# A change to a kernel

A Trainium2 kernel in raw Bass. Each change is traced through the code before it is run; then its result is given, and at the end why.

## The inputs

From the reference program:

~~~python
D_MODEL = 1024
BATCH = 1
SEQ = 256
DEPTH = 2
DEC_BATCH = 8
DEC_SEQ = 1
PAST_LEN = 1024
PAGE_SIZE = 128
HEAD_DIM = 128
ROPE_THETA = 500000.0
EPS = 1e-6
QBLK = 128
NEG = -1e30
N_EVEN = (DEPTH + 1) // 2
N_ODD = DEPTH // 2
A_HEADS = 4
A_QK_DIM = HEAD_DIM // 2
A_WIDTH = A_HEADS * HEAD_DIM
B_HEADS = 4
B_WIDTH = B_HEADS * HEAD_DIM
IDX_HEADS = 4
IDX_DIM = 64
IDX_TOPK = 256
C_HEADS = 4
C_WIDTH = C_HEADS * HEAD_DIM
CMP_BLK = 32
CMP_STRIDE = 16
CMP_HIDDEN = 256
SEL_BLK = 64
N_SEL = 16
C_WINDOW = 512
FORCE_BONUS = 1e4
D_PAIRS = ((128, 1), (512, 4), (2048, 16))
D_HEADS = 4
D_WIDTH = D_HEADS * HEAD_DIM
EVEN_SPLITS = (A_WIDTH, A_WIDTH, A_WIDTH, A_WIDTH, B_WIDTH, HEAD_DIM, HEAD_DIM, B_WIDTH, IDX_HEADS * IDX_DIM, IDX_DIM, IDX_HEADS)
E_EVEN = sum(EVEN_SPLITS)
ODD_SPLITS = (C_WIDTH, HEAD_DIM, HEAD_DIM, HEAD_DIM, HEAD_DIM, HEAD_DIM, HEAD_DIM, 3 * C_HEADS, C_WIDTH) + (D_WIDTH,) * (3 * len(D_PAIRS)) + (D_WIDTH,)
E_ODD = sum(ODD_SPLITS)
~~~

The reference program's inputs, by name, type and shape:

~~~text
x_prompt: float32 [1, 256, 1024]
x_sample: float32 [8, 1, 1024]
cache_a_k: float32 [1, 80, 128, 4, 2, 64]
cache_a_v: float32 [1, 80, 128, 4, 128]
cache_b_k: float32 [1, 80, 128, 128]
cache_b_v: float32 [1, 80, 128, 128]
cache_b_idx: float32 [1, 80, 128, 64]
cache_c_cmp_k: float32 [1, 80, 128, 128]
cache_c_cmp_v: float32 [1, 80, 128, 128]
cache_c_sel_k: float32 [1, 80, 128, 128]
cache_c_sel_v: float32 [1, 80, 128, 128]
state_c_win_k: float32 [1, 8, 512, 128]
state_c_win_v: float32 [1, 8, 512, 128]
state_d_k0: float32 [1, 8, 128, 4, 128]
state_d_v0: float32 [1, 8, 128, 4, 128]
state_d_k1: float32 [1, 8, 512, 4, 128]
state_d_v1: float32 [1, 8, 512, 4, 128]
state_d_k2: float32 [1, 8, 1024, 4, 128]
state_d_v2: float32 [1, 8, 1024, 4, 128]
page_table: int32 [8, 8]
pre_norm: float32 [2, 1024]
post_norm: float32 [2, 1024]
w_in_even: float32 [1, 1024, 3652]
w_out_even: float32 [1, 1024, 1024]
diff_lambda: float32 [1, 4, 64]
w_in_odd: float32 [1, 1024, 6924]
w_out_odd: float32 [1, 1024, 1024]
cmp_pos: float32 [1, 2, 32, 128]
cmp_w1: float32 [1, 2, 32, 128, 256]
cmp_w2: float32 [1, 2, 256, 128]
~~~

## The kernel

This version passes the check below. Parts that the changes do not touch are left out, as marked.

~~~python
import math
from contextlib import ExitStack
import numpy as np
import concourse.bass as bass
from concourse import mybir
F32 = mybir.dt.float32
I32 = mybir.dt.int32
ALU = mybir.AluOpType
ACT = mybir.ActivationFunctionType
AX = mybir.AxisListType
D = 1024
KT = D // 128
HD = 128
H = 4
NB = 8
# ... lines 16 to 45 left out
    at = 0
# ... lines 47 to 58 left out
        at, n = CONST[name]
# ... lines 60 to 114 left out
    at = 1804
    for g in range(3):
        for kind in "qk":
# ... lines 118 to 134 left out
TILES = dict(idx=8, b=8, c=8, w=4)
PER_VALUES = dict(b=2, c=2, w=4)
# ... lines 137 to 154 left out
def even_order():
# ... lines 156 to 158 left out
    def product():
        b, half = products.pop(0)
        return [("score_a", b, half)] + ([("bcast", b + 1)] if half and 0 < b < NB - 1 else [])
    lead = {gap: product() for gap in range(6, 16)}
    inside = {0: ("turn_x", 0, 1), 1: ("turn_x", 0, 2)}
    gaps = {0: [("xn", 0, 1), ("index",)],
            1: [("decode_rows", 0, 0), ("lam",), ("pos",)],
            2: [("cache", 0, 0), ("cache", 0, 1)],
            3: [("cache", 0, 2), ("cache", 0, 3), ("query", "idx"), ("queries_turn", "a")],
            4: [("bcast", 0), ("bcast", 1), ("own", "idx"), ("cache", 0, 4), keys[0], ("cache", 0, 5)],
# ... lines 169 to 212 left out
    values = [("a_values", b, half) for b in range(NB) for half in range(2)]
    for b in range(NB):
# ... lines 215 to 302 left out
        at = self.made % self.banks
        assert at + k <= self.banks
        self.made += k
        self.filling = self.view[:, at * 512:(at + k) * 512]
        return max(0, self.made - self.banks)
    def arrive(self, k=1):
        at = self.read % self.banks
# ... lines 310 to 312 left out
def ap(view, *dims, at=0):
    return bass.AP(view.tensor, view.offset + at, [list(view.ap[0])] + [list(d) for d in dims])
def build(nc, ins, outs):
    ctx = ExitStack()
    with ctx:
# ... lines 318 to 320 left out
        def sem(name):
            if name not in sems:
                sems[name] = ctx.enter_context(nc.semaphore(name))
            return sems[name]
# ... lines 325 to 336 left out
        NW = sb("NW", [128, D])
        PD = sb("PD", [128, 2048])
        QD = sb("QD", [128, NB, 32])
        KN = sb("KN", [128, 8])
        QB = sb("QB", [128, H, 8])
# ... lines 342 to 345 left out
        kcT = KC[:, 0:512].rearrange("p (b c) -> p b c", b=NB)
        VC = KC[0:64, 512:1536].rearrange("p (b d) -> p b d", b=NB)
# ... lines 348 to 351 left out
        KTs = NW[:, :].rearrange("p (a b) -> p a b", a=4)
        SRC = SA[0:32, 128:192]
        kept_blocks = PD[0:8, 1024:2048]
        NWP = flat[0:8, 2048:3072]
        wT = C("normw")
        SM = sb("SM", [128, 2, 768])
        SRA = SM[:, :, :].rearrange("p a c -> p (a c)")[0:64, 0:1040]
        HR = [SM[:, 0, 0:512], PD[:, 0:512]]
        HS = PD[0:8, 512:1024]
        kept_keys = SM[:, :, :].rearrange("p a c -> p (a c)")[0:8, 512:1536]
        PT = sb("PT", [128, 768])
        GS = sb("GS", [8, 512])
        BM = sb("BM", [128, 384])
        masks = [BM[:, 0:128], BM[:, 128:384]]
        kcTp = sb("kcTp", [128, 16])
        VCp = sb("VCp", [16, HD])
        posT = sb("posT", [128, 64])
        W2 = sb("W2", [128, 2, 2, HD])
        bias1 = sb("bias1", [128, 2, 2])
# ... lines 371 to 378 left out
        table = sb("table", [8, NB], I32)
        tablef = sb("tablef", [8, NB])
        index = sb("index", [128, NB], I32)
        index2 = sb("index2", [128, 2, NB], I32)
        psum = ctx.enter_context(nc.psum_tensor("psum", [128, 8 * 512], F32))
        T = Ring(sem("T_full"), sem("T_free"), psum[:, 0:1024], 2)
        S = Ring(sem("S_full"), sem("S_free"), psum[:, 1024:2048], 2)
        P = Ring(sem("P_full"), sem("P_free"), psum[:, 2048:3072], 2)
        O = Ring(sem("O_full"), sem("O_free"), psum[:, 3072:3584], 1)
        DB = Ring(sem("D_full"), sem("D_free"), psum[:, 3584:4096], 1)
        own_bank = dict(idx=DB, b=DB, c=O, w=O)
# ... lines 390 to 422 left out
        def weights(name, parts, at=None):
# ... lines 424 to 460 left out
        def rows_of(event):
# ... lines 462 to 466 left out
            if kind == "keys" and a[1] < TILES[a[0]]:
                half, j = a[1] // 4, a[1] // 2 % 2
                if a[0] == "idx":
                    return [(f"idxk{half}", halves(ins["cache_b_idx"], half, range(NB), 256))]
# ... lines 471 to 527 left out
        def count(s, by=1):
            level[s.name] = level.get(s.name, 0) + by
            latest[:] = [s, level[s.name]]
            return level[s.name]
# ... lines 532 to 551 left out
        sc = HD ** -0.5
        for h in range(H):
# ... lines 554 to 683 left out
        def _(pe):
            mm = nc.tensor.matmul
            turned, used = {}, [0]
            def tr(out, in_):
                n = in_.shape[0]
                return nc.tensor.transpose(out, in_, C("ident", n)[:, 0:n])
# ... lines 690 to 696 left out
            def pos():
                pe.wait_ge(sem("extra_in"), 48)
                pe.wait_ge(T.free, T.claim())
                tr(T.filling[:, 0:64], posr).then_inc(T.full, 1)
# ... lines 701 to 723 left out
            def open_rows(l, i, t):
# ... lines 725 to 728 left out
                for k in range(KT // 2):
                    mm(P.filling[:, 0:n], xT[:, k, t * 128:(t + 1) * 128], w[:, k * n:(k + 1) * n],
                       start=k == 0, stop=False)
                begun["rows"] = KT // 2
            def prompt_rows(t, w, n):
# ... lines 734 to 738 left out
                for k in range(first, KT):
                    last = mm(out[:, 0:n], xT[:, k, t * 128:(t + 1) * 128], w[:, k * n:(k + 1) * n],
                              start=k == 0, stop=k == KT - 1)
                last.then_inc(P.full, 1)
            def decode_rows_of(w, n):
# ... lines 744 to 746 left out
                for k in range(KT):
                    for g in range(4):
                        last = mm(out[32 * g:32 * g + 8, 0:q], xTs[:, k, :], w[:, k * n + g * q:k * n + (g + 1) * q],
# ... lines 750 to 767 left out
            def cache(kv, b):
# ... lines 769 to 771 left out
                for rq in range(2):
                    pe.wait_ge(T.free, T.claim())
                    tp = T.filling
                    for j in range(4):
                        c = b % 2 * 1024 + (rq * 4 + j) * 128
                        last = tr(tp[:, j * 128:(j + 1) * 128], slot[:, c:c + 128])
# ... lines 778 to 781 left out
            def compress(kv, r):
# ... lines 783 to 793 left out
                for h in range(2):
                    last = mm(out[:, h * 512:(h + 1) * 512],
# ... lines 796 to 804 left out
            def second(kv, j):
# ... lines 806 to 809 left out
                for b in range(4 * j, 4 * j + 4):
                    for h in range(2):
                        last = mm(out[0:NC_S, (b % 4) * HD:(b % 4 + 1) * HD],
# ... lines 813 to 815 left out
            def kc_turn():
                pe.wait_ge(sem("kc_roped"), due("pe", "kc_roped"))
                for half in range(2):
                    pe.wait_ge(T.free, T.claim())
                    tp = T.filling
                    for j in range(4):
                        b = half * 4 + j
                        last = tr(tp[:, j * 128:j * 128 + NC_S], kc_rows[0:NC_S, b * HD:(b + 1) * HD])
                    last.then_inc(T.full, 1)
            def do_prep(l, k):
# ... lines 826 to 830 left out
                for j, (t, _, c, w) in enumerate(p["blocks"]):
                    last = tr(tp[0:w, j * 128:(j + 1) * 128], zt[l][t][:, c:c + w])
                last.then_inc(T.full, 1)
                turned["prep", p["n"]] = T.made
            def scores(n):
# ... lines 836 to 842 left out
                for c, q, k in u["scores"]:
                    last = mm(out[:, c:c + k.shape[-1]], q, k, start=True, stop=True)
# ... lines 845 to 850 left out
            def probs(n):
# ... lines 852 to 855 left out
                for i0 in range(0, len(blocks), 4):
                    pe.wait_ge(T.free, T.claim())
                    tp = T.filling
                    for j, (m, k) in enumerate(blocks[i0:i0 + 4]):
                        c = m * u["nk"] + k * u["kw"]
                        last = tr(tp[0:u["kw"], j * 128:(j + 1) * 128], SM[:, n % 2, c:c + u["kw"]])
# ... lines 862 to 864 left out
            def output(n):
# ... lines 866 to 871 left out
                for m in range(u["pmaps"]):
                    for k in range(u["kt"]):
                        i = m * u["kt"] + k
                        last = mm(out[:, m * HD:(m + 1) * HD], PT[0:u["kw"], i * 128:(i + 1) * 128],
# ... lines 876 to 878 left out
            def index_turn():
# ... lines 880 to 882 left out
                for j in (0, 1):
                    pe.wait_ge(T.free, T.claim())
                    tp = T.filling
                    for i in range(4):
                        h, t = 2 * j + i // 2, i % 2
                        last = tr(tp[0:64, i * 128:(i + 1) * 128], z[t][:, ZE["qi"] + 64 * h:ZE["qi"] + 64 * h + 64])
# ... lines 889 to 891 left out
                for t in (0, 1):
                    last = tr(tp[0:64, t * 128:(t + 1) * 128], z[t][:, ZE["ki"]:ZE["ki"] + 64])
                last.then_inc(T.full, 1)
                turned["index"] = T.made
            def index_scores():
                pe.wait_ge(T.free, turned["index"])
                for t in (0, 1):
                    nk = 128 * (t + 1)
                    for j in (0, 1):
                        pe.wait_ge(S.free, S.claim())
                        out = S.filling
                        for i in (0, 1):
                            last = mm(out[:, i * nk:(i + 1) * nk],
# ... lines 905 to 908 left out
            query_of = dict(idx=(ZE["qi"], 64, ZE["ki"], "qi"), b=(ZE["qb"], HD, ZE["kb"], "kb"),
                            c=(ZO["qc"], HD, None, "qc"))
            key_of = dict(c="ksel", w="kwin")
            value_of = dict(b=(0, ZE["vb"], 2), c=(1, ZO["vsel"], 1), w=(1, ZO["vwin"], 2))
            def query(kind):
                q, w, k, name = query_of[kind]
                zs = zt[1 if kind == "c" else 0][2]
                roped(name, 2)
# ... lines 917 to 923 stand in the diff
                turned["query"] = T.made
                turned["key", kind] = T.made
            def key(kind):
                roped(key_of[kind], 2)
                k = ZO[key_of[kind]]
                pe.wait_ge(T.free, T.claim())
                tp = T.filling
                tr(tp[0:HD, 0:8], zt[1][2][0:8, k:k + HD]).then_inc(T.full, 1)
                turned["key", kind] = T.made
            def own(kind):
                w = 64 if kind == "idx" else HD
# ... lines 935 to 937 left out
                for b in range(NB):
                    g = 32 * (b % 4)
                    last = mm(bank.filling[g:g + 32, 0:8], QD[0:w, b, :], KN[0:w, :], start=b < 4, stop=b >= 4)
                last.then_inc(bank.full, 1)
                mark(("own_used", kind), bank.full, bank.made)
            def head_weights():
                pe.wait_ge(O.free, O.claim())
                mm(O.filling[:, 0:4], C("e128", 8), zt[0][2][0:8, ZE["wi"]:ZE["wi"] + 4], start=True, stop=True)\
                    .then_inc(O.full, 1)
            def keys(kind, s):
                w = 64 if kind == "idx" else HD
                if s >= 1:
                    half, j, pair = (s - 1) // 4, (s - 1) // 2 % 2, (s - 1) % 2
                    if (s - 1) % 4 == 0:
                        pe.wait_ge(DB.free, DB.claim())
                        if kind == "c":
                            if half == 0:
                                pe.wait_ge(sem("block_mask"), 1)
# ... lines 956 to 962 stand in the diff
                        last.then_inc(DB.full, 1)
                        mark(("keys_used", kind, s - 1), DB.full, DB.made)
                    else:
                        last.then_inc(sem("keys_used"), 1)
                        used[0] += 1
                        mark(("keys_used", kind, s - 1), sem("keys_used"), used[0])
                if s < TILES[kind]:
                    half, j, pair = s // 4, s // 2 % 2, s % 2
                    name = f"idxk{half}" if kind == "idx" else f"{kind}k{half}_{j}"
# ... lines 972 to 983 stand in the diff
                        release(name, T.full, T.made)
            def index_sum(part):
                pe.wait_ge(sem("relu_rows"), 1)
                pe.wait_ge(DB.free, DB.claim())
                n = 512 if part < 2 else 1
                mm(DB.filling[0:8, 0:n], small[:, 16:24], IR[:, part * 512:part * 512 + n],
                   start=True, stop=True).then_inc(DB.full, 1)
            def own_mask():
                pe.wait_ge(sem("kept"), 1)
                pe.wait_ge(O.free, O.claim())
                mm(O.filling[:, 0:1], C("e128", 8), small[0:8, 50:51], start=True, stop=True).then_inc(O.full, 1)
            def mask_keys(half):
                pe.wait_ge(sem("kept"), 1)
                pe.wait_ge(O.free, O.claim())
                mm(O.filling[:, :], C("e128", 8), kept_keys[:, half * 512:(half + 1) * 512],
                   start=True, stop=True).then_inc(O.full, 1)
            def dec_new_T(rows, n):
                pe.wait_ge(T.free, T.claim())
                tp = T.filling
                for g in range(n):
                    last = tr(tp[0:8, g * rows:(g + 1) * rows], PN[0:rows, g, :])
                last.then_inc(T.full, 1)
            def turn(kind):
                sr = SR[0] if kind == "b" else SR[1]
                pe.wait_ge(sem("dec_probs"), due("pe", "dec_probs"))
                for r in range(TILES[kind]):
# ... lines 1010 to 1012 left out
                    last = tr(tp[:, r % 4 * 128:r % 4 * 128 + 128], sr[:, r * 128:(r + 1) * 128])
# ... lines 1014 to 1017 left out
            def values(kind, s):
                tiles, per = TILES[kind], PER_VALUES[kind]
                l, v, i = value_of[kind]
                if s == 0:
# ... lines 1022 to 1024 left out
                    mm(DB.filling[0:32, 0:HD], PNT[0:8, 0, 0:32], zt[l][2][0:8, v:v + HD], start=True, stop=False)
# ... lines 1026 to 1029 left out
                for b in range(per * s, per * s + per):
                    for r in range(tiles):
                        c = ((b % per) * tiles + r) * HD
                        g = 32 * (r % 4)
                        last = mm(out[g:g + 32, 0:HD], PD[:, r * 256 + b * 32:r * 256 + b * 32 + 32],
                                  slot[:, c:c + HD], start=b == 0 and 0 < r < 4,
                                  stop=b == NB - 1 and r >= tiles - 4)
                if b == NB - 1:
# ... lines 1038 to 1043 left out
            def spread(kind):
                pe.wait_ge(sem("dec_head"), due("pe", "dec_head"))
                pe.wait_ge(O.free, O.claim())
                mm(O.filling[0:8, :], C("bm32"), HR[0 if kind in "ab" else 1], start=True, stop=True).then_inc(O.full, 1)
            def queries_turn(g):
# ... lines 1049 to 1052 left out
                for h in range(H):
                    last = tr(T.filling[:, h * 8:h * 8 + 8], z[0:8, q + 128 * h:q + 128 * h + 128])
                last.then_inc(T.full, 1)
                turned["queries"], turned["group"] = T.made, g
            def on_all_rows(bank, b):
                pe.wait_ge(T.free, turned["queries"])
                pe.wait_ge(bank.free, bank.claim())
                for h in range(H):
                    last = tr(bank.filling[:, h * 128:(h + 1) * 128], ap(QB[:, h, b:b + 1], [0, 128]))
# ... lines 1062 to 1065 left out
            def own_a():
                pe.wait_ge(sem("own_a"), 1)
                pe.wait_ge(DB.free, DB.claim())
                mm(DB.filling[0:64, 0:8], C("e64", 8), small[0:8, 32:40], start=True, stop=True).then_inc(DB.full, 1)
            def a_scores(half):
                pe.wait_ge(sem("scored"), n_products)
                pe.wait_ge(DB.free, DB.claim())
                for j in range(4):
                    r = half * 4 + j
                    last = tr(DB.filling[0:64, j * 128:(j + 1) * 128], SA[:, r * 64:(r + 1) * 64])
                last.then_inc(DB.full, 1)
            def a_turn():
# ... lines 1078 to 1080 left out
                for r in range(ROWS):
                    last = tr(tp[:, r * 64:(r + 1) * 64], SRA[:, r * 128:(r + 1) * 128])
                last.then_inc(T.full, 1)
                dec_new_T(64, 1)
            def a_values(b, half):
                if b + half == 0:
                    pe.wait_ge(sem("pd_pairs"), 1)
                    pe.wait_ge(S.free, S.claim(2))
                    mm(S.filling[0:32, 0:512], PNT[0:8, 1, 0:32], zt[0][2][0:8, ZE["va"]:ZE["va"] + 512],
# ... lines 1090 to 1093 left out
                for j in range(4):
                    r, g = half * 4 + j, 32 * j
                    last = mm(S.filling[g:g + 32, 0:512], PD[:, r * 256 + b * 32:r * 256 + b * 32 + 32],
                              slot[:, j * 512:(j + 1) * 512], start=b + half == 0 and j > 0,
                              stop=b == NB - 1 and half == 1)
                if b == NB - 1 and half == 1:
# ... lines 1100 to 1104 left out
            def fold_in():
# ... lines 1106 to 1108 left out
                for j in range(4):
                    c = ZO["kcr"] if j < 2 else ZO["vcr"]
                    last = tr(tp[:, j * 128:(j + 1) * 128], zt[1][j % 2][:, c:c + 128])
                last.then_inc(T.full, 1)
                turned["fold"] = T.made
            def fold(kv, half):
# ... lines 1115 to 1117 left out
                for r in range(16 * half, 16 * half + 16):
# ... lines 1119 to 1124 left out
                    last = mm(out[g:g + NC_P, 0:CH], ap(QK[:, 5, at:at + 1], [CS, NC_P]),
# ... lines 1126 to 1131 left out
            def hidden(kv):
# ... lines 1133 to 1135 left out
                for h in range(2):
                    last = mm(out[:, h * 16:h * 16 + NC_P], PT[:, 512 + h * 128:512 + (h + 1) * 128],
                              C("fold")[:, 0:NC_P], start=True, stop=True)
                last.then_inc(T.full, 1)
            def second_prompt(kv):
                pe.wait_ge(sem("gelu"), due("pe", "gelu"))
                pe.wait_ge(O.free, O.claim())
                for h in range(2):
                    last = mm(O.filling[0:NC_P, 0:HD], BM[:, h * 16:h * 16 + NC_P], W2[:, kv, h, :],
                              start=h == 0, stop=h == 1)
                last.then_inc(O.full, 1)
            def key_prompt():
                pe.wait_ge(sem("kcp_roped"), 1)
                pe.wait_ge(T.free, T.claim())
                tr(T.filling[:, 0:NC_P], BM[0:NC_P, 128:256]).then_inc(T.full, 1)
                turned["key_prompt"] = T.made
            def cmp_scores():
# ... lines 1153 to 1155 left out
                for b in range(NB):
                    last = mm(out[0:32, 0:NC_S], QD[:, b, :], kcT[:, b, 0:NC_S], start=b == 0, stop=b == NB - 1)
                last.then_inc(DB.full, 1)
            def cmp_turn():
                pe.wait_ge(sem("dec_probs"), due("pe", "dec_probs"))
                pe.wait_ge(T.free, T.claim())
                tr(T.filling[0:NC_S, 0:32], SRC[:, 0:NC_S]).then_inc(T.full, 1)
            def cmp_values():
                pe.wait_ge(sem("imp_in"), 1)
                pe.wait_ge(O.free, O.claim())
                mm(O.filling[0:8, 0:NSEL], small[0:NC_S, 24:32], C("overlap", NC_S), start=True, stop=True)\
# ... lines 1167 to 1170 left out
                for b in range(NB):
                    g = 32 * (b % 4)
                    last = mm(out[g:g + 32, 0:HD], PD[0:NC_S, b * 32:b * 32 + 32], VC[0:NC_S, b, :],
                              start=b < 4, stop=b >= NB - 4)
# ... lines 1175 to 1178 left out
            def d_scores():
                pe.wait_ge(sem("own_d"), 1)
                pe.wait_ge(O.free, O.claim())
                mm(O.filling[0:32, 0:12], C("e32", 8), small[0:8, 32:44], start=True, stop=True).then_inc(O.full, 1)
# ... lines 1183 to 1231 left out
        def _(eng):
            act = nc.scalar.activation
            copy = nc.scalar.copy
# ... lines 1235 to 1238 left out
            act(stat[:, 43:44], stat[:, 42:43], ACT.Sqrt).then_inc(sem("act_chain"), 1)
            eng.wait_ge(sem("act_chain"), count(sem("act_chain")))
            def t_copy(dst, src):
                copy(dst, src).then_inc(T.free, 1)
                eng.wait_ge(T.free, count(T.free))
# ... lines 1244 to 1261 left out
            def to_xT(t, weight=None):
                n = TOK[t][1]
                for half in range(2):
                    tp = t_arrive()
                    if weight is not None:
                        for j in range(4):
                            k = half * 4 + j
                            signal = T.free if j == 3 else sem("act_chain")
# ... lines 1270 to 1277 left out
                    t_copy(dst, ap(tp[:, 0:1], [128, 4], [1, n]))
# ... lines 1279 to 1283 left out
            def set_end(kv):
                copy(ap(rowsT[:, 512:513], [PLANE, 16]), posT[:, kv * CB + 16:kv * CB + 32])\
                    .then_inc(sem("act_chain"), 1)
                eng.wait_ge(sem("act_chain"), count(sem("act_chain")))
            def pos():
                tp = t_arrive()
                t_copy(posT[:, :], tp[:, 0:64])
# ... lines 1291 to 1299 left out
            def copy_z(l, i, t):
# ... lines 1301 to 1312 left out
                if at:
                    signal = sem("act_chain") if w else P.free
# ... lines 1315 to 1329 left out
            def quarters(z, n, signal):
                q = n // 4
                for g in range(4):
                    s = signal if g == 3 else sem("act_chain")
                    copy(z[0:8, g * q:(g + 1) * q], P.reading[32 * g:32 * g + 8, 0:q]).then_inc(s, 1)
# ... lines 1335 to 1348 left out
            def gate(l, i):
# ... lines 1350 to 1352 left out
                quarters(z[:, c:c + n], n, sem("act_chain"))
                if level.get("gate_tanh_s"):
                    eng.wait_ge(sem("gate_used"), level["gate_tanh_s"])
                for g in range(at // 128, 4):
                    s = sem("gate_tanh_s") if g == 3 else sem("act_chain")
                    act(GS[:, g * 128 - at:g * 128 - at + 128], P.reading[32 * g:32 * g + 8, 0:128], ACT.Tanh, scale=0.5)\
# ... lines 1359 to 1388 left out
            def cache(kv, b):
                for rq in range(2):
                    tp = t_arrive()
                    t_copy(ap(rowsT[:, rq * 4 * PLANE + b * 64:rq * 4 * PLANE + b * 64 + 1],
                              [PLANE, 4], [8 * PLANE, 2], [1, 64]),
                           ap(tp[:, 0:1], [128, 4], [1, 2], [2, 64]))
            def compress(kv, r):
                if r == CB - 1:
                    eng.wait_ge(*marks["upper_done", kv])
                    copy(ap(rowsT[:, 511:512], [PLANE, 16]), posT[:, kv * CB:kv * CB + 16]).then_inc(sem("tail_set"), 1)
                    eng.wait_ge(sem("tail_set"), count(sem("tail_set")))
            def hidden_copy(kv, hp, step, n, out, free, banks):
                for h in range(2):
                    signal, by = (free, banks) if h else (sem("act_chain"), 1)
# ... lines 1403 to 1406 left out
            def hid_out(kv):
                eng.wait_ge(P.full, P.arrive(2))
                hp = P.reading
                copy(bias1[:, kv, :], ap(hp[:, 511:512], [512, 2])).then_inc(sem("act_chain"), 1)
                eng.wait_ge(sem("act_chain"), count(sem("act_chain")))
# ... lines 1412 to 1419 left out
            def kc_turn():
                for half in range(2):
                    tp = t_arrive()
                    t_copy(kcT[:, half * 4:half * 4 + 4, 0:NC_S], ap(tp[:, 0:1], [128, 4], [1, NC_S]))
            def do_prep(l, k):
# ... lines 1425 to 1431 left out
                t_copy(QK[0:p["rows"], p["slot"], 0:w], tp[0:p["rows"], 0:w])
            def scores(n):
# ... lines 1434 to 1436 left out
                for m in range(u["maps"]):
                    x = SM[:, n % 2, m * nk:(m + 1) * nk]
                    signal = sem("act_chain")
# ... lines 1440 to 1444 left out
            def probs(n):
                u = units[n]
                blocks = u["pmaps"] * u["kt"]
                for i0 in range(0, blocks, 4):
# ... lines 1449 to 1452 left out
                    t_copy(PT[0:u["kw"], i0 * 128:(i0 + k) * 128], tp[0:u["kw"], 0:k * 128])
            def index_turn():
                for j in range(3):
                    tp = t_arrive()
                    w = 512 if j < 2 else 256
                    t_copy(QK[0:64, 3 + j, 0:w], tp[0:64, 0:w])
            def query(kind):
                w = 64 if kind == "idx" else HD
                tp = t_arrive()
                if asked:
                    eng.wait_ge(*marks["keys_used", asked[-1], TILES[asked[-1]] - 1])
# ... lines 1464 to 1470 stand in the diff
            def key(kind):
                tp = t_arrive()
                if kind == "w":
# ... lines 1474 to 1486 stand in the diff
                    accum_out=stat[0:rows, 21:22]).then_inc(sem("dec_exp"), 1)
                eng.wait_ge(sem("dec_exp"), count(sem("dec_exp")))
            def soft(kind):
                dec_exp(128, TILES[kind] * 128 + 1, SR[0] if kind == "b" else SR[1])
            def dec_new(rows, n, s):
                tp = t_arrive()
                t_copy(PNT[:, 0:n, 0:rows], ap(tp[0:8, 0:1], [rows, n], [1, rows]))
                eng.sem_inc(sem(s), 1)
                count(sem(s))
            def turn(kind):
                eng.wait_ge(sem("pd_zero"), due("act", "pd_zero"))
                for r in range(0, TILES[kind], 4):
                    tp = t_arrive()
                    for j in (0, 1):
                        signal = T.free if j else sem("act_chain")
                        copy(ap(PD[:, r * 256 + 144 * j:r * 256 + 144 * j + 1], [256, 4], [36, 4], [1, H]),
                             ap(tp[:, 16 * j:16 * j + 1], [128, 4], [36, 4], [1, H])).then_inc(signal, 1)
                        eng.wait_ge(signal, count(signal))
            def turn_new(kind):
                tp = t_arrive()
                for j in (0, 1):
                    signal = T.free if j else sem("act_chain")
                    copy(ap(PNT[:, 0, 16 * j:16 * j + 1], [4, 4], [1, H]), ap(tp[0:8, 16 * j:16 * j + 1], [36, 4], [1, H]))\
# ... lines 1510 to 1513 left out
            def queries_turn(g):
# ... lines 1515 to 1517 left out
                t_copy(QB[:, :, :], ap(tp[:, 0:1], [8, H], [1, 8]))
            def bcast(b):
# ... lines 1520 to 1522 left out
                t_copy(queries[b % 2], tp[:, :])
# ... lines 1524 to 1527 left out
            def a_turn():
                tp = t_arrive()
                t_copy(SA[:, :], tp[:, :])
# ... lines 1531 to 1536 left out
            def fold_in():
                tp = t_arrive()
                eng.wait_ge(*marks["qk", kb[1]])
                t_copy(QK[:, 5, :], tp[:, :])
            def hidden(kv):
# ... lines 1542 to 1544 left out
                for h in range(2):
                    x = BM[:, 32 + 16 * h:32 + 16 * h + NC_P]
                    signal = sem("gelu_tanh") if h else sem("act_chain")
                    act(x, x, ACT.Tanh, scale=GELU_C).then_inc(signal, 1)
                    eng.wait_ge(signal, count(signal))
            def key_prompt():
                tp = t_arrive()
                t_copy(kcTp[:, 0:NC_P], tp[:, 0:NC_P])
            def cmp_scores():
                dec_exp(32, NC_S, SRC)
            def cmp_turn():
                tp = t_arrive()
                eng.wait_ge(sem("pd_zero"), due("act", "pd_zero"))
                copy(ap(PD[0:NC_S, 0:1], [36, NB], [1, H]), ap(tp[0:NC_S, 0:1], [4, NB], [1, H]))\
                    .then_inc(sem("act_chain"), 1)
                eng.wait_ge(sem("act_chain"), count(sem("act_chain")))
                t_copy(SA[0:NC_S, 96:128], tp[0:NC_S, 0:32])
# ... lines 1562 to 1567 left out
            def d_turn():
                tp = t_arrive()
                eng.wait_ge(sem("pd_zero"), due("act", "pd_zero"))
                for g in range(3):
                    n = DN[g]
                    signal = T.free if g == 2 else sem("act_chain")
                    copy(ap(PD[0:n, g * 256:g * 256 + 1], [36, NB], [1, H]),
                         ap(tp[0:n, g * 32:g * 32 + 1], [4, NB], [1, H])).then_inc(signal, 1)
# ... lines 1576 to 1589 left out
        def _(eng):
            V = nc.vector
            tt, ts, stt = V.tensor_tensor, V.tensor_scalar, V.scalar_tensor_tensor
            mul, add, sub = ALU.mult, ALU.add, ALU.subtract
            step = sem("dve_chain")
            def wait_own(s, by=1):
                eng.wait_ge(s, count(s, by))
# ... lines 1597 to 1632 left out
            def norm(t, layer=None):
# ... lines 1634 to 1646 left out
                V.reciprocal(r, x).then_inc(step, 1)
# ... lines 1648 to 1667 left out
            def norm_y(l, t):
# ... lines 1669 to 1677 left out
                stt(Y[t][0:n], Y[t][0:n], r, NW[0:n, :], mul, mul).then_inc(step, 1)
# ... lines 1679 to 1684 left out
            def table_rows():
                eng.wait_ge(sem("const_in"), 16)
                V.tensor_copy(ap(RT[0:8, 128:129], [2, 64], [1, 2]), ap(C("e64", 8)[:, 0:1], [1, 64], [0, 2]))\
# ... lines 1688 to 1690 left out
                V.tensor_copy(tablef[:, :], table[:, :]).then_inc(sem("table_ready"), 1)
                wait_own(sem("table_ready"))
            def do_index():
# ... lines 1694 to 1697 left out
                V.tensor_copy(index[:, :], at).then_inc(sem("index"), 1)
# ... lines 1699 to 1702 left out
            def do_lam():
                eng.wait_ge(sem("extra_in"), 48)
                for j in range(2):
                    V.tensor_tensor_reduce(out=RT[:, 128:192], in0=lamr[:, j * 128:j * 128 + 64],
# ... lines 1707 to 1719 left out
            def after_copy(l, i, t):
# ... lines 1721 to 1727 left out
                    wait_own(step)
                    stt(g, copied[l, i, t][0][0:n, at:at + w], stat[0:n, 49 + t:50 + t], g, mul, mul)\
                        .then_inc(sem("gated"), 1)
                    wait_own(sem("gated"))
                for name, heads, stride, half in ROPED[l].get(i, ()):
                    eng.wait_ge(*marks["z", l, i, t])
# ... lines 1734 to 1739 stand in the diff
                    eng.wait_ge(sem("gl_tanh"), due("dve", "gl_tanh"))
                    g = z[:, ZO["gl"]:ZO["gl"] + 12]
                    ts(g, g, 1.0, 0.5, add, mul).then_inc(step, 1)
                    wait_own(step)
            def gated(l, i):
# ... lines 1745 to 1748 left out
                ts(GS[:, 0:w], GS[:, 0:w], 1.0, 0.5, add, mul).then_inc(step, 1)
                wait_own(step)
                tt(g, g, GS[:, 0:w], mul).then_inc(sem("gate_used"), 1)
# ... lines 1752 to 1758 left out
            def scores(n):
# ... lines 1760 to 1766 left out
                for m in range(u["maps"]):
# ... lines 1768 to 1771 left out
                    V.tensor_tensor_reduce(out=out, in0=scored, in1=u["mask"], scale=-u["scale"], scalar=BIG,
# ... lines 1773 to 1775 left out
            def combine(n):
# ... lines 1777 to 1780 left out
                V.reciprocal(stat[:, 16:18], den).then_inc(step, 1)
# ... lines 1782 to 1788 left out
            def output(n):
# ... lines 1790 to 1794 left out
                if kind == "a":
                    V.tensor_copy(z[:, ZE["qa"] + 128 * h:ZE["qa"] + 128 * h + 128], o[:, 0:128]).then_inc(O.free, 1)
# ... lines 1797 to 1799 left out
                V.reciprocal(r, den).then_inc(step, 1)
# ... lines 1801 to 1846 left out
            def take_largest(x, n, w8):
                for _ in range(n):
                    V.max(w8, x).then_inc(step, 1)
                    wait_own(step)
                    V.match_replace(x, w8, x, -BIG).then_inc(step, 1)
# ... lines 1852 to 1871 left out
            def own(kind):
                dst = small[:, 9:10] if kind == "idx" else small[:, 8:9]
                bank = own_bank[kind]
                eng.wait_ge(bank.full, bank.arrive())
                V.tensor_tensor_reduce(out=small[:, 0:8], in0=bank.reading[:, 0:8], in1=C("bm128"), scale=1.0,
                                       scalar=0.0, op0=mul, op1=add, accum_out=dst).then_inc(bank.free, 1)
                wait_own(bank.free)
            def head_weights():
                eng.wait_ge(O.full, O.arrive())
                V.tensor_tensor_reduce(out=small[:, 0:4], in0=O.reading[:, 0:4], in1=C("hm32"), scale=1.0,
# ... lines 1882 to 1885 left out
            def keys(kind, s):
# ... lines 1887 to 1891 left out
                if kind == "idx":
# ... lines 1893 to 1899 left out
                else:
                    sr = SR[0] if kind == "b" else SR[1]
                    ts(sr[:, half * 512:(half + 1) * 512], o[:, :], -(HD ** -0.5), None, mul)\
                        .then_inc(DB.free, 1)
                    wait_own(DB.free)
            def index_sum(part):
                n = 512 if part < 2 else 1
                eng.wait_ge(DB.full, DB.arrive())
                V.tensor_copy(work[:, part * 512:part * 512 + n], DB.reading[0:8, 0:n]).then_inc(DB.free, 1)
# ... lines 1909 to 1913 left out
            def mask_keys(half):
                eng.wait_ge(O.full, O.arrive())
                x = SR[0][:, half * 512:(half + 1) * 512]
                stt(x, O.reading[:, :], -(HD ** -0.5), x, mul, add).then_inc(O.free, 1)
                wait_own(O.free)
            def dec_soft(rows, n, scale, k, o, x):
# ... lines 1920 to 1922 left out
                V.tensor_reduce(stat[0:rows, 20:21], x[0:rows, 0:n], AX.X, ALU.min).then_inc(sem("dec_scaled"), 1)
                wait_own(sem("dec_scaled"))
                eng.wait_ge(sem("dec_exp"), due("dve", "dec_exp"))
                V.reciprocal(stat[0:rows, 22:23], stat[0:rows, 21:22]).then_inc(step, 1)
# ... lines 1927 to 1933 left out
            def zero_pd():
                V.memset(PD[:, :], 0.0).then_inc(sem("pd_zero"), 1)
# ... lines 1936 to 1947 left out
            def head_rows(l, wide, bank, banks=1):
# ... lines 1949 to 1951 left out
                tt(ap(HR[l][:, 0:1], [128, H], [1, 128]), src, hm, mul).then_inc(bank.free, banks)
# ... lines 1953 to 1958 left out
            def spread(kind):
# ... lines 1960 to 1962 left out
                if kind == "a":
                    V.tensor_copy(z[:, ZE["qa"]:ZE["qa"] + 512], o).then_inc(O.free, 1)
# ... lines 1965 to 1984 left out
            def score_a(b, half):
# ... lines 1986 to 1993 left out
                V.tensor_reduce(ap(SA[:, half * 256 + b * 8:half * 256 + b * 8 + 1], [64, 4], [1, 8]),
                                ap(slot[:, 0:1], [512, 4], [64, 8], [1, 64]), AX.X, add).then_inc(sem("scored"), 1)
                wait_own(sem("scored"))
            def new_a():
                zs = zt[0][2]
                for m in (0, 1):
                    tt(RT[0:8, 0:256], zs[0:8, ZE["qa"] + 256 * m:ZE["qa"] + 256 * m + 256],
                       zs[0:8, ZE["ka"] + 256 * m:ZE["ka"] + 256 * m + 256], mul).then_inc(step, 1)
                    wait_own(step)
                    signal = sem("own_a") if m else step
                    V.tensor_reduce(small[0:8, 32 + 4 * m:36 + 4 * m], ap(RT[0:8, 0:1], [64, 4], [1, 64]), AX.X, add)\
                        .then_inc(signal, 1)
                    wait_own(signal)
            def own_a():
                eng.wait_ge(DB.full, DB.arrive())
                V.tensor_tensor_reduce(out=small[0:64, 0:8], in0=DB.reading[0:64, 0:8], in1=C("hm64", 64), scale=1.0,
                                       scalar=0.0, op0=mul, op1=add, accum_out=small[0:64, 11:12]).then_inc(DB.free, 1)
                wait_own(DB.free)
            def a_scores(half):
# ... lines 2013 to 2023 left out
                V.memset(PD[:, :], 0.0).then_inc(step, 1)
                wait_own(step)
            def a_turn():
                eng.wait_ge(sem("pair_in"), 1)
                tt(ap(PD[:, 0:1], [256, ROWS], [36, NB], [1, H]), ap(SA[:, 0:1], [64, ROWS], [8, NB], [2, H]),
                   ap(SA[:, 1:2], [64, ROWS], [8, NB], [2, H]), add).then_inc(step, 1)
# ... lines 2030 to 2033 left out
            def a_values(b, half):
                if b == NB - 1 and half:
                    head_rows(0, True, S, 2)
            def a_norm(t):
                n = TOK[t][1]
                o, r = zt[0][t][0:n, ZE["qa"]:ZE["qa"] + 512], stat[0:n, 24 + 4 * t:28 + 4 * t]
                for h in range(H):
                    oh = o[:, 128 * h:128 * h + 128]
                    V.tensor_tensor_reduce(out=RT[0:n, 0:128], in0=oh, in1=oh, scale=1.0, scalar=0.0, op0=mul, op1=add,
                                           accum_out=r[:, h:h + 1]).then_inc(step, 1)
                    wait_own(step)
                ts(r, r, 1.0 / HD, EPS, mul, add).then_inc(sem("a_squares"), 1)
                wait_own(sem("a_squares"))
                eng.wait_ge(sem("a_rms"), due("dve", "a_rms"))
                V.reciprocal(r, stat[0:n, 44:48]).then_inc(step, 1)
# ... lines 2049 to 2051 left out
                oh = ap(o[:, 0:1], [128, H], [1, 128])
                tt(oh, oh, ap(r[:, 0:1], [1, H], [0, 128]), mul).then_inc(step, 1)
# ... lines 2054 to 2070 left out
            def y_weight(l, c, t):
# ... lines 2072 to 2074 left out
                tt(Y[t][:, half], pp[:, :], NW[:, half], mul).then_inc(sem("y_weighted"), 1)
# ... lines 2076 to 2083 left out
            def second(kv, j):
# ... lines 2085 to 2087 left out
                src = ap(o[0:NC_S, 0:1], [HD, 4], [1, HD]) if kv else o[0:NC_S, :]
                V.tensor_copy(dst, src).then_inc(O.free, 1)
                wait_own(O.free)
                if (kv, j) == (0, 1):
                    rope_of(kc_rows[0:NC_S, 0:1], NB, HD, 16, C("ropec", NC_S))
                    eng.sem_inc(sem("kc_roped"), 1)
            def fold(kv, half):
                eng.wait_ge(O.full, O.arrive())
                o = O.reading
                part = PT[:, 512:512 + CH]
                if half == 0:
                    V.tensor_copy(part, o[:, 0:CH]).then_inc(O.free, 1)
# ... lines 2100 to 2108 left out
            def second_prompt(kv):
                eng.wait_ge(O.full, O.arrive())
                dst = VCp[0:NC_P, :] if kv else BM[0:NC_P, 128:256]
                V.tensor_copy(dst, O.reading[0:NC_P, 0:128]).then_inc(O.free, 1)
                wait_own(O.free)
                if kv == 0:
                    rope_of(BM[0:NC_P, 128:129], 1, HD, 16, C("ropecp", NC_P))
# ... lines 2116 to 2126 left out
            def sum_d(g, j):
                slot, n = slot_of(f"dk{g}_{j}"), DN[g]
                V.tensor_reduce(SA[0:n, g * 32 + 16 * j:g * 32 + 16 * j + 16],
                                ap(slot[0:n, 0:1], [128, 16], [1, 128]), AX.X, add).then_inc(sem("scored"), 1)
                wait_own(sem("scored"))
            def cmp_scores():
                eng.wait_ge(DB.full, DB.arrive())
                ts(SRC[:, 0:NC_S], DB.reading[0:32, 0:NC_S], -(HD ** -0.5), None, mul).then_inc(DB.free, 1)
                wait_own(DB.free)
                dec_soft(32, NC_S, HD ** -0.5, 0, None, SRC)
# ... lines 2137 to 2139 left out
            def cmp_turn():
                eng.wait_ge(sem("imp_T"), 1)
                V.tensor_reduce(small[0:NC_S, 24:32], ap(SA[0:NC_S, 96:97], [4, NB], [1, H]), AX.X, add)\
                    .then_inc(sem("imp_in"), 1)
                wait_own(sem("imp_in"))
            def cmp_values():
# ... lines 2146 to 2153 left out
                V.tensor_copy(ap(kept_blocks[:, 0:1], [128, ROWS], [8, 16], [1, 8]),
                              ap(imp[:, 0:1], [0, ROWS], [1, 16], [0, 8])).then_inc(sem("block_mask"), 1)
                wait_own(sem("block_mask"))
            def own_d():
                for g in range(3):
                    q, k = ZO[f"qd{g}"], ZO[f"kd{g}"]
                    for c in (0, 256):
# ... lines 2161 to 2164 left out
                        V.tensor_reduce(small[0:8, at:at + 2], ap(RT[0:8, 0:1], [128, 2], [1, 128]), AX.X, add)\
# ... lines 2166 to 2168 left out
            def d_scores():
                eng.wait_ge(O.full, O.arrive())
                tt(ap(small[0:32, 0:1], [4, 3], [1, H]), ap(O.reading[0:32, 0:1], [4, 3], [1, H]),
                   ap(C("hm32", 32)[:, 0:1], [0, 3], [1, H]), mul).then_inc(O.free, 1)
                wait_own(O.free)
                V.tensor_reduce(small[0:32, 12:15], ap(small[0:32, 0:1], [4, 3], [1, H]), AX.X, add).then_inc(step, 1)
                wait_own(step)
                V.memset(SR[1][0:32, 0:384], BIG).then_inc(step, 1)
# ... lines 2177 to 2179 left out
                for g in range(3):
                    signal = DB.free if g == 2 else step
                    ts(SR[1][0:32, g * 128:g * 128 + DN[g]], s[0:32, g * 128:g * 128 + DN[g]], -(HD ** -0.5),
                       None, mul).then_inc(signal, 1)
                    wait_own(signal)
                dec_soft(32, 387, HD ** -0.5, 3, small[0:32, 12:15], SR[1])
                ts(SR[1][0:32, 0:387], SR[1][0:32, 0:387], stat[0:32, 22:23], None, mul).then_inc(step, 1)
                wait_own(step)
                dec_new(32, [384, 385, 386], C("bm32", 32), SR[1])
                zero_pd()
            def d_new_values():
                head_rows(1, True, DB)
            V.memset(stat[:, :], 0.0).then_inc(sem("stat_zero"), 1)
            wait_own(sem("stat_zero"))
            V.memset(small[:, :], 0.0).then_inc(step, 1)
            wait_own(step)
            V.memset(QD[:, :, :], 0.0).then_inc(step, 1)
            wait_own(step)
            stages = dict(xn=xn, norm_y=norm_y, table=table_rows, index=do_index, lam=do_lam, rows=rows, decode_rows=decode_rows,
                          gated=gated, scores=scores, combine=combine, output=output, index_scores=index_scores,
                          top_prompt=top_prompt, top_mask=top_mask, top=top, kept=kept, own=own,
                          head_weights=head_weights, keys=keys, index_sum=index_sum, own_mask=own_mask,
                          mask_keys=mask_keys, soft=soft, zero=zero, values=values, spread=spread, score_a=score_a, new_a=new_a, own_a=own_a,
                          a_scores=a_scores, a_turn=a_turn, a_values=a_values, a_norm=a_norm, mixed=mixed,
                          out_rows=out_rows, mix=mix, gelu=gelu, second=second, fold=fold, hidden=hidden,
# ... lines 2205 to 2210 left out
        def _(sp):
# ... lines 2212 to 2215 left out
            for name, queue, parts in items:
                if queue == "sp":
                    stream(sp, name, parts)
                if name == "win0_0":
# ... lines 2220 to 2222 left out
                    sp.dma_start(table[:, :], bass.AP(page.tensor, page.offset, [[1, NPG], [NPG, NB]]),
# ... lines 2224 to 2235 left out
                if name == "wout0_0":
                    sp.wait_ge(*marks["keys_used", "b", TILES["b"] - 1])
                    load_norm(NW[:, :], "post_norm", 0, "post_in")
# ... lines 2239 to 2245 left out
                if name == "wout1_1":
                    sp.wait_ge(*marks["keys_used", "w", TILES["w"] - 1])
                    load_norm(NW[:, :], "post_norm", 1, "post_in")
# ... lines 2249 to 2279 left out
def out_shapes():
    seq, dec = 256, NB
    o = [("y_prompt", (1, seq, D)), ("y_sample", (dec, 1, D))]
    for tag, n, t in (("p_", 1, seq), ("s_", dec, 1)):
        even = [("a_k", (1, n, t, H, 2, 64)), ("a_v", (1, n, t, H, HD)), ("b_k", (1, n, t, HD)),
                ("b_v", (1, n, t, HD)), ("b_idx", (1, n, t, 64))]
        o += [(tag + a, s) for a, s in even]
    def odd(tag, n, t, win, ds):
        r = [(tag + a, (1, n, t, HD)) for a in ("c_cmp_k", "c_cmp_v", "c_sel_k", "c_sel_v")]
        r += [(tag + a, (1, n, win, HD)) for a in ("c_win_k", "c_win_v")]
        for g, w in enumerate(ds):
            r += [(tag + f"d_{kv}{g}", (1, n, w, H, HD)) for kv in "kv"]
# ... lines 2292 to 2317 left out
~~~

## The check

Each version is built for the chip and then run in the instruction-level simulator with its race detector on. The run must end, and the outputs must be finite and agree with the reference within bounds. A version can fail by a data race, a semaphore race, a deadlock, NaN or inf, wrong values, a read of memory that it has not written, or a refusal by the build. The simulator fills memory that was never written with NaN and refuses most reads of bytes that still belong to an earlier tile.

## Change 1, to the kernel above

~~~diff
--- before.py
+++ after.py
@@ -917,7 +917,8 @@
                 pe.wait_ge(T.free, T.claim())
                 tp = T.filling
                 for h in range(H):
-                    last = tr(tp[0:w, h * 8:h * 8 + 8], zs[0:8, q + w * h:q + w * h + w])
+                    last = tr(tp[:, h * 8:h * 8 + 8], GS[:, h * 128:(h + 1) * 128] if kind == "idx" else
+                              zs[0:8, q + w * h:q + w * h + w])
                 if k is not None:
                     last = tr(tp[0:w, 32:40], zs[0:8, k:k + w])
                 last.then_inc(T.full, 1)
@@ -956,7 +957,11 @@
                             mm(DB.filling[:, :], C("e128", 8), kept_blocks[:, half * 512:(half + 1) * 512],
                                start=True, stop=False)
                     pe.wait_ge(T.free, turned["keys", kind, s - 1])
-                    for q in range(4):
+                    for q, i in ((q, i) for q in range(4 if kind == "idx" else 0) for i in range(2)):
+                        last = mm(DB.filling[32 * q:32 * q + 32, pair * 256 + i * 128:pair * 256 + i * 128 + 128],
+                                  QD[64 * i:64 * i + 64, 4 * j + q, :], NW[64 * i:64 * i + 64, q * 128:(q + 1) * 128],
+                                  start=j + pair + i == 0, stop=j + pair == 2)
+                    for q in range(0 if kind == "idx" else 4):
                         last = mm(DB.filling[32 * q:32 * q + 32, pair * 256:pair * 256 + 256], QD[0:w, 4 * j + q, :],
                                   KTs[0:w, q, :], start=j + pair == 0 and kind != "c", stop=j + pair == 2)
                     if (s - 1) % 4 == 3:
@@ -972,12 +977,15 @@
                     per = NB if kind == "idx" else 4
                     pe.wait_ge(*arrival[name])
                     slot = slot_of(name)
-                    for two in range(2):
+                    for two in range(1 if kind == "idx" else 2):
                         pe.wait_ge(T.free, T.claim())
                         tp = T.filling
                         for i in range(4):
-                            c = ((4 * j + 2 * two + i // 2) % per * 4 + 2 * pair + i % 2) * w
-                            last = tr(tp[0:w, i * 128:(i + 1) * 128], slot[:, c:c + w])
+                            if kind == "idx":
+                                c = ((4 * j + i) * 4 + 2 * pair) * w
+                            else:
+                                c = ((4 * j + 2 * two + i // 2) % per * 4 + 2 * pair + i % 2) * w
+                            last = tr(tp[:, i * 128:(i + 1) * 128], slot[:, c:c + 128])
                         last.then_inc(T.full, 1)
                     turned["keys", kind, s] = T.made
                     if s % 4 == 3 or kind != "idx" and s % 2:
@@ -1464,7 +1472,7 @@
                     eng.wait_ge(*marks["own_used", asked[-1]])
                 asked.append("w" if kind == "c" else kind)
                 signal = T.free if kind == "c" else sem("act_chain")
-                copy(ap(QD[0:w, 0, 0:1], [36, NB], [1, H]), ap(tp[0:w, 0:1], [1, NB], [8, H])).then_inc(signal, 1)
+                copy(ap(QD[:, 0, 0:1], [36, NB], [1, H]), ap(tp[:, 0:1], [1, NB], [8, H])).then_inc(signal, 1)
                 eng.wait_ge(signal, count(signal))
                 if kind != "c":
                     t_copy(KN[0:w, :], tp[0:w, 32:40])
@@ -1474,13 +1482,12 @@
                     eng.wait_ge(*marks["own_used", "c"])
                 t_copy(KN[:, :], tp[:, 0:8])
             def keys(kind, s):
-                w = 64 if kind == "idx" else HD
                 if s < TILES[kind]:
-                    for two in range(2):
+                    for two in range(1 if kind == "idx" else 2):
                         tp = t_arrive()
                         if two == 0 and s:
                             eng.wait_ge(*marks["keys_used", kind, s - 1])
-                        t_copy(NW[0:w, two * 512:(two + 1) * 512], tp[0:w, :])
+                        t_copy(NW[:, two * 512:(two + 1) * 512], tp[:, :])
             def dec_exp(rows, n, x):
                 eng.wait_ge(sem("dec_scaled"), due("act", "dec_scaled"))
                 act(x[0:rows, 0:n], x[0:rows, 0:n], ACT.Exp, scale=-1.0, bias=stat[0:rows, 20:21],
@@ -1734,6 +1741,10 @@
                     c = (ZE, ZO)[l][name]
                     tab = C("rope", n)[:, 48 * t:48 * t + 48]
                     rope_of(z[:, c:c + 1], heads, stride, half, tab[:, 0:16] if half == 8 else tab[:, 16:48])
+                    if (l, i, t) == (0, 0, 2):
+                        V.tensor_copy(ap(GS[:, 0:1], [128, H], [64, 2], [1, 64]), ap(z[:, c:c + 1], [64, H], [0, 2], [1, 64]))\
+                            .then_inc(step, 1)
+                        wait_own(step)
                     eng.sem_inc(sem("roped"), 1)
                     count(sem("roped"))
                 if (l, i) == (1, 2):
~~~

### Trace

1. The hunks in order.
- PE `query`: for `idx` the source is `GS[:, h*128:(h+1)*128]`; the output is `tp[:, h*8:h*8+8]` in ring T.
- PE `keys`, matmuls: `idx` gets eight matmuls a step, operands on partitions `64*i`, output 128 columns of DB; `QD`, `NW`.
- PE `keys`, transposes: one T claim a step for `idx`, new `c`, sources 128 wide from the `idxk` slot.
- ACT `query`: the copy into `QD` takes 128 partitions.
- ACT `keys`: one `t_arrive` a step for `idx`; the copy into `NW` takes 128 partitions.
- DVE `after_copy`: a new `V.tensor_copy` into `GS` at `(l, i, t) == (0, 0, 2)`, on `step`, before `roped`.

2. Who writes `GS` before PE reads it? The new copy has destination dims `[128, H], [64, 2], [1, 64]`: offsets 128h + 64d + e, from 0 to 511, all of the `[8, 512]` tile. The source `[64, H], [0, 2], [1, 64]` reads each head twice, 256 columns from `c`. It sits inside `for name, ... in ROPED[l].get(i, ())`, so it runs once for every name of part 0 and the last name decides the content. `ROPED` is left out, as is the line that sets the partition count of `z`; neither is judged here. `wait_own(step)` comes before `eng.sem_inc(sem("roped"), 1)`, and PE runs `roped(name, 2)` with name "qi". If "qi" is the name of part 0, the read follows the write.

3. Can the gate overwrite `GS` before the transposes have read it? ACT writes `GS` in `gate` with a Tanh of `P.reading`. In `gaps`, `("decode_rows", 0, 0)` is in gap 1 and `("query", "idx")` in gap 3. A gate placed after `query` on ACT comes behind that stage's `t_arrive()`, which needs the `T.full` of the last transpose. The position of the first gate is in the lines left out, so this stays open.

4. Query transposes. `tr` takes n = 8, so the input is `[8, 128]` and the output `[128, 8]` at columns 0, 8, 16, 24. The ACT copy reads `[1, NB], [8, H]`, columns 0 to 31, and all 128 partitions of those are now written. The key transpose fills only `tp[0:64, 32:40]`, and `t_copy(KN[0:w, :], tp[0:w, 32:40])` reads just that. `QD[64:128]` gets a second copy of the query; `own` reads `QD[0:w]`, unchanged. For b and c, w = 128 and the slices equal the old ones. No unwritten byte is read.

5. Key transposes. The slot holds 8 batches × 256 columns = 2048, four rows of 64 for each batch. For s = 0 (j = 0, pair = 0), c = 0, 256, 512, 768. For s = 1, c = 128, 384, 640, 896. For s = 3 (j = 1, pair = 1), i = 3: c = (7·4 + 2)·64 = 1920, ending at 2048, inside the slot. Block i is batch 4j + i, with row 2·pair on partitions 0 to 63 and row 2·pair + 1 on 64 to 127. The old `KTs[0:64, q, :]` held those two rows side by side in columns 0 to 127 and 128 to 255, which matches the new output columns `pair*256 + i*128`. The layout agrees.

6. T ring counts. PE claims once per `idx` step and ACT arrives once, 8 each over s = 0 to 7, against 16 each before. `turned["keys", kind, s] = T.made` is met by the single `t_copy`. The wait on `marks["keys_used", kind, s - 1]` is under `two == 0`, which remains, so `NW[:, 0:512]` is rewritten only after the matmuls that read it. The removed second trip carried only its own claim and arrival, and the two go together.

7. Written-bits in DB, one bank at columns 3584 to 4095. Does a `start` clear another group's sum? For each quadrant q, the first step (j = 0, pair = 0) issues i = 0 with `start=True` to columns 0 to 127. The Trainium skill, "PSUM — Partial Sum Buffer", states that this clears the bits of the whole bank on the quadrants written, and that later matmuls overwrite where the bit is clear. So i = 1 overwrites columns 128 to 255, and the step with pair = 1 overwrites 256 to 383 and 384 to 511. The steps with j = 1 find the bits set and add. At s − 1 = 4 the bank is claimed again and j + pair + i = 0 starts anew. On the written-bits alone, the sums are formed as before.

8. Row tiles. The first step issues, in order:
- (q 0, i 0): operands on partitions 0 to 63, output DB partitions 0 to 31, columns 0 to 127.
- (q 0, i 1): operands on partitions 64 to 127, output DB partitions 0 to 31, columns 128 to 255.
- (q 1, i 0), (q 1, i 1) do the same on partitions 32 to 63, up to (q 3, i 1) on 96 to 127.

The Trainium skill, "TensorE: Matmul & The Clock Gate", states that the row position of a tile comes from the start partition of `lhsT` and `rhs`, and that matmuls in distinct row groups run at the same time; start and end are in program order, but they overlap. Here i = 0 is row position 0 and i = 1 is row position 64, both legal and the same for both operands.

Is anything between the two? The loop body is the `mm` alone. The wait, `pe.wait_ge(T.free, turned["keys", kind, s - 1])`, precedes all eight, and the only increment is on `last`. Both matmuls write the same bank and the same quadrant. The PSUM page says different row tiles may not access one bank at once, that software must synchronise them, and that two such writes of one tiling mode into one bank × quadrant raise the collision error at four or more fp32 columns; disjoint columns give no protection. These write 128 columns each. The old loop had every operand on `0:w`, one row tile, where queue order suffices. The new pair is an unordered bank conflict, met in the first `keys("idx", 1)` and in every later step.

9. Remaining places. No memory is added. The DVE copy has one SBUF input and `wait_own(step)` after it; the wait before it is in `rope_of`, left out. All new matmul outputs stay inside one bank, the largest at columns 384 to 511. The SP waits on `keys_used` for b and w are untouched.

10. Weighing. Ring counts, layout, bounds and written-bits close in steps 4 to 7. The content and timing of `GS` depend on lines left out and are only possible faults. The conflict in step 8 stands in printed lines and occurs on every schedule: two row tiles write DB, bank 7, in the same quadrant with no semaphore between them. The forecast is a data race, a PSUM bank conflict at the first index-key matmuls.

Verdict before the run: it fails with a data race (chance of passing: 27 in 100).

### Result

The version failed with a data race.

~~~text
PsumBankConflict: PSUM bank conflict (core 0): PE WRITE(psum) and the earlier PE WRITE(psum) both use PSUM bank 7, partitions 0-31, and nothing orders them: the earlier instruction is PE instruction #257 and engine PE is only synchronized with PE instructions through #207. PSUM collision: two Tensor Engine matmuls from different row tiles (stationary operands at SBUF partitions 0 and 64, tiling mode 64x32) write the same PSUM bank quadrant (partitions 0-31 and 0-31) without ordering. The PE array runs different row tiles of one tiling mode concurrently; on trn2 this is NRT error 1004 (PSUM_COLLISION) at 4 or more fp32 columns per matmul and silently wrong sums at 1-2 columns.
Prior Instruction I-386 :  PE Matmult wait:S[T_free]>=22 out=[dt.float32@psum_set+3584:[[4096, 32], [1, 128]]] in=[dt.float32@NW_set:[[1024, 64], [1, 128]], dt.float32@QD_set:[[256, 64], [1, 32]]] start_tensor_calc=True stop_tensor_calc=False tile_size=(64, 32) tile_position=(0, 0) 
Current Instruction I-387 :  PE Matmult out=[dt.float32@psum_set+3712:[[4096, 32], [1, 128]]] in=[dt.float32@NW_set+65536:[[1024, 64], [1, 128]], dt.float32@QD_set+16384:[[256, 64], [1, 32]]] start_tensor_calc=False stop_tensor_calc=False tile_size=(64, 32) tile_position=(64, 0) 
~~~

## Trying a fix

Step 8 of the trace found this. I-386 is `(q 0, i 0)`, with operands from partition 0 and output at column 3584. I-387 is `(q 0, i 1)`, with `NW` and `QD` from partition 64 and output at column 3712. Both write bank 7, partitions 0-31, and no wait separates them.

~~~diff
--- before.py
+++ after.py
@@ -958,8 +958,12 @@
                                start=True, stop=False)
                     pe.wait_ge(T.free, turned["keys", kind, s - 1])
-                    for q, i in ((q, i) for q in range(4 if kind == "idx" else 0) for i in range(2)):
+                    for q, i in ((q, i) for i in range(2 if kind == "idx" else 0) for q in range(4)):
                         last = mm(DB.filling[32 * q:32 * q + 32, pair * 256 + i * 128:pair * 256 + i * 128 + 128],
                                   QD[64 * i:64 * i + 64, 4 * j + q, :], NW[64 * i:64 * i + 64, q * 128:(q + 1) * 128],
-                                  start=j + pair + i == 0, stop=j + pair == 2)
+                                  start=j + pair + i == 0, stop=j + pair + i == 3)
+                        if i == 0 and q == 3:
+                            last.then_inc(sem("keys_used"), 1)
+                            used[0] += 1
+                            pe.wait_ge(sem("keys_used"), used[0])
                     for q in range(0 if kind == "idx" else 4):
                         last = mm(DB.filling[32 * q:32 * q + 32, pair * 256:pair * 256 + 256], QD[0:w, 4 * j + q, :],
~~~

Four matmuls of row tile 0 finish before row tile 64 starts. The next step is already ordered through ACT's wait on `keys_used` and PE's wait on `T.free`. `used[0]` counts the extra increments, so later marks stay exact. Each quadrant still starts once, and now stops on its last matmul. What remains is the content and timing of `GS`, which rest on left-out lines and could show as wrong values or a race. Chance of passing: 77 in 100.

The patched version passed the check.

The run confirms that a wait between the two row tiles ends the conflict; the patched version was not run on a chip. The patch cures the fault and keeps the change. It gives up the overlap of the `i == 0` and `i == 1` matmuls, across different quadrants too. "Each quadrant still starts once" holds per claim of DB: `idx` claims it twice, at s − 1 = 0 and 4. The new `stop` was not tested alone and is not proven necessary.

## Why change 1 failed

The rule is in the message and in the Trainium skill, "PSUM — Partial Sum Buffer": different row tiles of one tiling mode run concurrently and may not write one bank and quadrant unsynchronised. Before the change every operand stood on `0:w`, one row tile, where matmul order sufficed.

A chip would be harmed: at 128 columns, within the range of four or more, both sources give error 1004 (not run).

The trace in hindsight. Step 8 decided it and named the reported pair, with bank 7; the layout of step 5 and the ring counts of step 6 also hold. Steps 2 and 3 rested on left-out lines (`ROPED`, the partition count of `z`, the place of the first gate) and step 9 on the unprinted `rope_of`. The patched version keeps the `GS` lines unchanged and passed, which settles those doubts for the simulator alone; the trace named them only as possible faults.

To carry over. When a change slices matmul operands at different start partitions, list the row position and the output bank and quadrant of all matmuls with no wait between them, not only of neighbours. Two row tiles of one tiling mode that write the same bank and quadrant with no wait or explicit drain between them collide even on disjoint columns.
